# A change to a kernel

A Trainium2 kernel in Tile. Each change is traced through the code before it is run; then its result is given, and at the end why.

## The inputs

From the reference program:

~~~python
D_MODEL = 1024
BATCH = 1
SEQ = 512
DEPTH = 1
DEC_BATCH = 8
DEC_SEQ = 4
PAST_LEN = 512
PAGE_SIZE = 128
D_MIX = D_MODEL
H_ATT = 4
ATT_DQ = 64
ATT_KDIM = 2 * ATT_DQ
ATT_DV = D_MIX // 2 // H_ATT
H_ML = 4
ML_DH = D_MIX // 2 // H_ML
FFN_DIM = 2816
NUM_BUCKETS = 32
MAX_DISTANCE = 128
Q_BLOCK = 128
MLSTM_CHUNK = 64
EPS = 1e-6
D_IN = H_ATT * (2 * ATT_KDIM + ATT_DV) + 4 * H_ML * ML_DH + 2 * H_ML
kernel_name = 'hymba_diffattn_mlstm_macaron_step'
_drawn_inputs = setup_inputs
def setup_inputs(seed: int = 0) -> dict:
    key = jax.random.key(seed)
    ks = jax.random.split(key, 24)
    n_pages = PAST_LEN // PAGE_SIZE
    n_used = DEC_BATCH * n_pages
    n_phys = n_used + n_used // 4
    def nrm(k, shape, s):
        return jax.random.normal(k, shape, jnp.float32) * s
    x_prompt = nrm(ks[0], (BATCH, SEQ, D_MODEL), 1.0)
    x_sample = nrm(ks[1], (DEC_BATCH, DEC_SEQ, D_MODEL), 1.0)
    cache_k = nrm(ks[2], (DEPTH, n_phys, PAGE_SIZE, H_ATT, ATT_KDIM), 1.0)
    cache_v = nrm(ks[3], (DEPTH, n_phys, PAGE_SIZE, H_ATT, ATT_DV), 1.0)
    state_C = nrm(ks[4], (DEPTH, DEC_BATCH, H_ML, ML_DH, ML_DH), 0.1)
    state_n = nrm(ks[5], (DEPTH, DEC_BATCH, H_ML, ML_DH), 0.1)
    state_m = nrm(ks[6], (DEPTH, DEC_BATCH, H_ML), 1.0)
    page_table = jax.random.permutation(ks[7], n_phys)[:n_used].reshape(DEC_BATCH, n_pages).astype(jnp.int32)
    rel_bias = nrm(ks[8], (NUM_BUCKETS, H_ATT), 0.5)
    norm_gains = 1.0 + nrm(ks[9], (DEPTH, 6, D_MODEL), 0.05)
    ffn_w_gate = nrm(ks[10], (DEPTH, 2, D_MODEL, FFN_DIM), D_MODEL ** -0.5)
    ffn_w_up = nrm(ks[11], (DEPTH, 2, D_MODEL, FFN_DIM), D_MODEL ** -0.5)
    ffn_w_down = nrm(ks[12], (DEPTH, 2, FFN_DIM, D_MODEL), FFN_DIM ** -0.5)
    w_in = nrm(ks[13], (DEPTH, D_MODEL, D_IN), D_MODEL ** -0.5)
    b_i = nrm(ks[14], (DEPTH, 1, H_ML), 0.1)
    b_f = jnp.linspace(3.0, 6.0, H_ML, dtype=jnp.float32)[None, None, :] + nrm(ks[15], (DEPTH, 1, H_ML), 0.1)
    b_gates = jnp.concatenate([b_i, b_f], axis=1)
    lam_q = nrm(ks[16], (DEPTH, 2, ATT_DQ), 0.1)
    lam_k = nrm(ks[17], (DEPTH, 2, ATT_DQ), 0.1)
    attn_norm = 1.0 + nrm(ks[18], (DEPTH, ATT_DV), 0.05)
    mlstm_norm = 1.0 + nrm(ks[19], (DEPTH, ML_DH), 0.05)
    w_out = nrm(ks[20], (DEPTH, D_MIX, D_MODEL), D_MIX ** -0.5)
    return {'x_prompt': x_prompt, 'x_sample': x_sample, 'cache_k': cache_k, 'cache_v': cache_v,
            'state_C': state_C, 'state_n': state_n, 'state_m': state_m, 'page_table': page_table,
            'rel_bias': rel_bias, 'norm_gains': norm_gains, 'ffn_w_gate': ffn_w_gate, 'ffn_w_up': ffn_w_up,
            'ffn_w_down': ffn_w_down, 'w_in': w_in, 'b_gates': b_gates, 'lam_q': lam_q, 'lam_k': lam_k,
            'attn_norm': attn_norm, 'mlstm_norm': mlstm_norm, 'w_out': w_out}
def setup_inputs(seed=0):
    import zlib
    import numpy as np
    out = dict(_drawn_inputs(seed))
    spreads = {}
    factors = {'lam_q': 8.0, 'lam_k': 15.978, 'mlstm_norm': 2.971, 'attn_norm': 3.76}
    for name, (base, spread) in spreads.items():
        noise = np.random.default_rng([zlib.crc32(name.encode()), seed]).standard_normal(out[name].shape)
        drawn = base * np.exp(spread * noise) if base else spread * noise
        out[name] = __import__('jax').numpy.asarray(drawn.astype(out[name].dtype))
    for name, factor in factors.items():
        out[name] = (out[name] * factor).astype(out[name].dtype)
    return out
~~~

## The kernel

This version passes the check below. Parts that the changes do not touch are left out, as marked.

~~~python
import math
from contextlib import ExitStack
import numpy as np
import concourse.bass as bass
import concourse.tile as tile
from concourse import mybir
from concourse.bass import IndirectOffsetOnAxis
F32 = mybir.dt.float32
F32R = mybir.dt.float32r
I32 = mybir.dt.int32
AF = mybir.ActivationFunctionType
ALU = mybir.AluOpType
# ... lines 13 to 19 left out
T = SEQ + NS
HA = T // 2
# ... lines 22 to 30 left out
KT = D // 128
KF = FFN // 128
BAND = slice(128 - NS, 128)
WK = 4
PLAIN = 4
KEEP = 16
OWN = KF - KEEP
KH = KEEP // 2
# ... lines 39 to 77 left out
def _constants():
# ... lines 79 to 89 left out
    hh = np.arange(H)
    mix.add("dmask", (ch[:, None] == hh[None, :]) & cv[:, None])
# ... lines 92 to 107 left out
    su.add("delta", np.repeat(hh[:, None] == hh[None, :], NS, axis=1))
# ... lines 109 to 147 left out
    while gens:
        gens = [g for g in gens if next(g, StopIteration) is not StopIteration]
class _Halves:
    def __init__(self, *tiles):
        self.tiles = tiles
    def __getitem__(self, key):
        p, k, *c = key
        if isinstance(k, slice):
            a, b = k.indices(KT)[:2]
            assert a // WK == (b - 1) // WK
            k, i = slice(a % WK, a % WK + b - a), a // WK
        else:
            k, i = k % WK, k // WK
        return self.tiles[i][(p, k, *c)]
class _Builder:
    def __init__(self, tc, ins, outs, ctx):
        self.tc = tc
        self.nc = tc.nc
        self.i = ins
        self.o = outs
        self.ctx = ctx
        self.cb, self.cm, self.cs = _constants()
    def cols(self, half):
        return slice(0, HA) if half == 0 else slice(HA, T)
    def hw(self, half):
        return HA if half == 0 else HB
    def load_raw(self, src, cols):
        nk = src.shape[1]
        t = self.raw.tile([128, 8, 256], F32, name="raw")
        self.nc.sync.dma_start(out=t[:, 0:nk, 0:cols], in_=src)
        return t
    def split(self, raw, nk, c0, pool=None, step=WK, into=None, r0=0):
        wh, wl = into or self.w_tiles(pool)
        w = []
        for k0 in range(0, nk, step):
            n = min(step, nk - k0)
            r = slice(r0 + k0, r0 + k0 + n)
            self.parts(raw[:, k0:k0 + n, c0:c0 + 128], wh[:, r], wl[:, r])
            w += [(wh[:, k, :], wl[:, k, :]) for k in range(r.start, r.stop)]
        return w
    def parts(self, src, high, low):
        self.nc.scalar.copy(out=high, in_=src)
        self.nc.vector.tensor_tensor(out=low, in0=src, in1=high.bitcast(F32), op=ALU.subtract)
    def w_tiles(self, pool=None):
        return [(pool or self.wt).tile([128, KT, 128], F32R, name=name) for name in ("wh", "wl")]
    def mm3(self, ps, w, xh, xl, k0, first, last):
        nc = self.nc
        for k, (wh, wl) in enumerate(w):
            st = first and k == 0
            sp = k0 + k == last - 1
            nc.tensor.matmul(ps, lhsT=wh, rhs=xh(k0 + k), start=st, stop=False)
            nc.tensor.matmul(ps, lhsT=wh, rhs=xl(k0 + k), start=False, stop=False)
            self.last_mm = nc.tensor.matmul(ps, lhsT=wl, rhs=xh(k0 + k), start=False, stop=sp).ins
            yield
    def mmh(self, ps, w, hs, half):
        hh, hl = hs[half][:2]
        return self.mm3(ps, w, lambda k: hh[:, k, :], lambda k: hl[:, k, :], 0, True, KT)
    def acc_tile(self, half):
        return self.acc.tile([128, 512], F32, name="acc")[:, 0:self.hw(half)]
    def smp_tile(self, half):
        return self.smp.tile([128, 512], F32, name="smp")[:, 0:self.hw(half)]
    def ps_tile(self):
        return self.aux.tile([128, 512], F32, name="aux")
    def table(self):
        self.tc.keep_in_program_order(self.nc.scalar.preload_act_table_set("natural_log_exp_and_others"))
    def rstd_act(self, src, dim, out):
        nc = self.nc
        n = out.shape[0]
        nc.scalar.activation(out=out, in_=src, func=AF.Ln, scale=1.0 / dim, bias=self.eps[0:n, 0:1])
        nc.scalar.activation(out=out, in_=out, func=AF.Exp, scale=-0.5)
    def rstd(self, ss, n, out):
        ps = self.ps_tile()
        self.nc.tensor.matmul(ps[:, 0:n], lhsT=self.ones, rhs=ss, start=True, stop=True)
        self.rstd_act(ps[:, 0:n], D, out)
    def h_tiles(self, half, ffn=False):
        n = self.hw(half)
        pool, name = (self.ha, "ha") if ffn else (self.h8, "h8")
        return [pool.tile([128, KT, HA], F32R, name=name)[:, :, 0:n] for _ in range(2)]
    def h_high(self, half, k, gi, hh, xk=None):
        xk = self.X[:, k, self.cols(half)] if xk is None else xk
# ... lines 228 to 235 stand in the diff
        ss = self.tmp.tile([128, HA], F32, name="ssp%d" % half, bufs=1)[:, 0:n]
        for k in range(KT):
            if k == 0:
                sq = ss
            elif adder and half:
                sq = self.tmp.tile([128, HA], F32, name="sqe", bufs=4)[:, 0:n]
            else:
                sq = self.tmp.tile([128, HA], F32, name="sq", bufs=3)[:, 0:n]
            nc.scalar.activation(out=sq, in_=self.X[:, k, self.cols(half)], func=AF.Square)
            if k:
                eng = adder if adder and (half == 0 or k < 5) else nc.vector
                eng.tensor_tensor(out=ss, in0=ss, in1=sq, op=ALU.add)
            yield
        hs[half] = (*hs[half][:2], ss, None)
    def rs(self, hs, half):
        hh, hl, ss, r = hs[half]
        if r is None:
            if hs[1 - half][3] is None:
                self.r = self.rp.tile([128, T], F32, name="r")
            r = self.r[:, self.cols(half)]
            self.rstd(ss, self.hw(half), r)
            hs[half] = (hh, hl, ss, r)
        return r
    def post_tiles(self, pool, name):
        self.yt = [pool.tile([128, KT, HA], F32, name=name)[:, :, 0:self.hw(half)] for half in range(2)]
        self.ssp = [self.tmp.tile([128, HA], F32, name="ssp%d" % half, bufs=1)[:, 0:self.hw(half)] for half in range(2)]
    def post_evac(self, ps, m, half, gi, first, add=False, minus=False):
        nc = self.nc
        if add:
            y = self.yt[half][:, m, :]
            nc.vector.tensor_tensor(out=y, in0=ps, in1=y, op=ALU.add)
            ps = y
        g = (self.minus if minus else self.gain)[:, gi * KT + m:gi * KT + m + 1]
        ss = self.ssp[half]
        sq = ss if first else self.tmp.tile([128, HA], F32, name="sqe", bufs=4)[:, 0:self.hw(half)]
        nc.scalar.activation(out=sq, in_=ps, func=AF.Square)
        if not first:
            nc.vector.tensor_tensor(out=ss, in0=ss, in1=sq, op=ALU.add)
        self.last_evac = nc.scalar.activation(out=self.yt[half][:, m, :], in_=ps, func=AF.Copy, scale=g).ins
    def bridge_rstd(self, half):
        r = self.tmp.tile([128, HA], F32, name="rpost", bufs=1)[:, 0:self.hw(half)]
        self.rstd(self.ssp[half], self.hw(half), r)
        return r
    def bridge(self, half, r, gi, hs):
        nc = self.nc
# ... lines 281 to 297 stand in the diff
        _run(self.h_sums(hs, half))
        yield
    def ffn_views(self, li):
        return [self.i[n][0, li].rearrange("(k p) m -> p k m", p=128)
                for n in ("ffn_w_gate", "ffn_w_up", "ffn_w_down")]
    def ffn_first(self, li, between=None, lead=None):
        raws = lead or [self.raw.tile([128, 8, 256], F32, name="raw") for _ in range(2)]
        for sub in range(2):
            cs = slice(sub * 128, sub * 128 + 128)
            n = WK if sub == 0 and between else KT
            for k0 in range(0, KT, n):
                for t, w in zip(raws, self.ffn_views(li)):
                    if lead is not None and sub == k0 == 0 and t is raws[0]:
                        continue
                    self.nc.sync.dma_start(out=t[:, k0:k0 + n, cs], in_=w[:, k0:k0 + n, cs])
                    if between and sub and t is raws[0]:
                        between()
        return raws
    def ffn_weights(self, li, first=None, skip=0):
        wg, wu, _ = self.ffn_views(li)
        for mc in range(PLAIN // 2):
            cs = slice(mc * 256, mc * 256 + 256)
            if mc == 0:
                rg, ru = first or self.ffn_first(li)
            else:
                rg = self.load_raw(wg[:, :, cs], 256)
                ru = self.h8.tile([128, 8, 256], F32, name="h8")
                self.nc.sync.dma_start(out=ru, in_=wu[:, :, cs])
            for sub in range(2):
                for r in (rg, ru):
                    if skip:
                        skip -= 1
                    else:
                        yield self.split(r, KT, sub * 128, step=KT)
    def u_tiles(self, li, ctx):
        return ctx.enter_context(self.tc.tile_pool(name="u%d" % li, bufs=1))
    def right_parts(self, gi, place, pool):
        nc = self.nc
        n = place[:, 0:KT]
        def scaled(k0):
            for k in range(k0, k0 + WK):
                nc.vector.scalar_tensor_tensor(out=n[:, k, :], in0=self.X[:, k, :],
                                               scalar=self.minus[:, gi * KT + k:gi * KT + k + 1], in1=self.r,
                                               op0=ALU.mult, op1=ALU.mult)
        scaled(0)
        yield
        h8 = self.h8, "h8"
        places = {p: [(pool, "t")] if p in (1, 5, 6) else [h8] for p in PRODUCTS}
        quarters = [tuple(n[:, k:k + WK, c:c + HALF] for k in (0, WK) for c in (0, HALF))]
        making = self.factors(places, quarters, PRODUCTS)
        for _ in range(2):
            next(making)
            yield
        scaled(WK)
        yield from making
    def factors(self, places, ns, order):
        nc = self.nc
        self.t = t = {p: [] for p in order}
        def less(out, x, y):
            nc.vector.tensor_tensor(out=out, in0=x, in1=y, op=ALU.subtract)
        def neither(out, x, y):
            nc.vector.scalar_tensor_tensor(out=out, in0=x, scalar=-1.0, in1=y, op0=ALU.mult, op1=ALU.subtract)
        for p in order:
            for i, (n11, n12, n21, n22) in enumerate(ns):
                if p == 5:
                    less(n11, n11, n12)
                elif p == 6:
                    neither(n11, n22, n11)
                elif p == 7:
                    less(n12, n22, n12)
                elif p == 4:
                    neither(n21, n21, n11)
                pool, name = places[p][i]
                x = pool.tile([128, 2, WK, HALF], F32R, name=name)
                t[p].append(x)
                self.parts({1: n11, 5: n11, 6: n11, 2: n21, 7: n12, 3: n22, 4: n21}[p], x[:, 0], x[:, 1])
                yield
    def seven(self, ps, p, w, cs=slice(0, 128), first=False, last=False):
        nc = self.nc
        wh, wl = w
        n = WK * len(self.t[p])
        for k in range(n):
            high, low = (self.t[p][k // WK][:, a, k % WK, :] for a in range(2))
# ... lines 381 to 383 left out
            nc.tensor.matmul(ps, lhsT=wh[:, k, cs], rhs=low, start=False, stop=False, skip_group_check=True)
            self.last_mm = nc.tensor.matmul(ps, lhsT=wl[:, k, cs], rhs=high, start=False, stop=sp,
                                            skip_group_check=True).ins
# ... lines 387 to 445 left out
    def ffn(self, li, hs, ws, gpre, gpost, finish, before=None, u=None, lead=None, done=None):
# ... lines 447 to 451 left out
        with ExitStack() as ctx:
            own = u if u is not None else self.u_tiles(li, ctx)
# ... lines 454 to 525 left out
            factors = ctx.enter_context(tc.tile_pool(name="t%d" % li, bufs=3))
            place = own.tile([128, 2 * OWN, T], F32, name="u")
# ... lines 528 to 531 left out
            def raws(m):
                if m == PLAIN:
                    g = place[:, KT:2 * OWN].rearrange("p k t -> p (k t)")[:, 0:2048].rearrange("p (k m) -> p k m", k=KT)
                else:
                    g = self.raw.tile([128, 8, 256], F32, name="raw")
# ... lines 537 to 567 left out
            def put(m, uu):
                i = 2 * (m - KEEP)
                if i == 0:
                    self.own = own.tile([128, 2 * OWN, T], F32R, name="u")
                s = self.own[:, i:i + 4].rearrange("p (a b) t -> p a b t", a=2)
# ... lines 573 to 576 left out
            self.down(li, ns, rows, factors, ctx.enter_context(tc.tile_pool(name="late%d" % li, bufs=2)), xd, gpost,
                      finish)
    def down(self, li, ns, rows, factors, late, xd, gpost, finish):
        nc, tc = self.nc, self.tc
        wd = self.ffn_views(li)[2]
        t, h8 = (factors, "t"), (self.h8, "h8")
        self.table()
        self.post_tiles(self.h8, "h8")
# ... lines 585 to 592 left out
        def raw(a, up, n=KH, pool=None):
            ts = []
            for j in range(2):
                x = pool(j) if pool else self.raw.tile([128, 8, 256], F32, name="raw")
                nc.sync.dma_start(out=x[:, 0:n], in_=rows_of(a, j, up, n))
                ts.append(x)
            return ts
        def more(ts, j, a, up):
            nc.gpsimd.dma_start(out=ts[j], in_=rows_of(a, j, up), accum_op=ALU.add)
        def parted(ts, i, n=KH):
            w = self.w_tiles()
            self.parts(ts[i // 2][:, 0:n, i % 2 * 128:i % 2 * 128 + 128], *(x[:, 0:n] for x in w))
            return w
        def plain(ps, w, half, k0, n, first, last):
            sl = halves[half]
            wh, wl = w
            for k in range(k0, k0 + n):
                h, low = (x[:, sl] for x in rows[KEEP + k])
                nc.tensor.matmul(ps, lhsT=wh[:, k, :], rhs=h, start=first and k == k0, stop=False, skip_group_check=True)
                nc.tensor.matmul(ps, lhsT=wh[:, k, :], rhs=low, start=False, stop=False, skip_group_check=True)
                self.last_mm = nc.tensor.matmul(ps, lhsT=wl[:, k, :], rhs=h, start=False,
                                                stop=last and k == k0 + n - 1, skip_group_check=True).ins
        u = raw(2, 1, OWN)
        g0 = raw(0, 0, KH, lambda j: self.x_tile(j, (128, KH, 256)))
        sums = raw(0, 1, KH, lambda j: late.tile([128, KH, 256], F32, name="late%d" % li))
        for j in range(2):
            more(sums, j, 1, 1)
        lead = [(i, 1, [0, 1]) for i in range(4)] + [(i, 0, [0]) for i in range(4)]
        held = []
        def close():
            i, up, hs, w, ps = held.pop(0)
            for half, p in zip(hs, ps):
                plain(p, w, half, OWN - 2, 2, False, True)
                nc.scalar.activation(out=y[half][:, 4 * up + i, :], in_=p, func=AF.Copy, scale=-1.0 if up else 1.0)
        for i, up, hs in lead:
            if i == 0 and not up:
                u = raw(2, 0, OWN)
            w = parted(u, i, OWN)
            ps = [self.ps_tile()[:, 0:HALF] if (i + half) % 2 else self.acc_tile(0) for half in hs]
            for half, p in zip(hs, ps):
                plain(p, w, half, 0, OWN - 2, True, False)
            held.append((i, up, hs, w, ps))
            if len(held) > 1:
                close()
            if i < 2 and up:
                _take(making, 2)
        close()
        g1 = raw(1, 0)
        a = []
        left = {5: sums, 1: g0, 6: sums, 2: g1, 7: g0}
        for p in DOWN:
            if p == 7:
                u1 = raw(1, 1)
                left[4] = u1
            for i in range(4):
                w = parted(left[p], i)
                if p == 1:
                    a.append(self.acc_tile(0) if i < 3 else self.smp_tile(0))
                ps = self.ps_tile()[:, 0:HALF] if p in (5, 2) else a[i]
                if i % 2 and p in (5, 6):
                    more(sums, i // 2, p - 5, 0)
                if i % 2 and p == 6:
                    more(g0, i // 2, 0, 1)
                self.seven(ps, p, w, first=p in (5, 1, 2), last=p in (5, 2, 4))
                m0, m1 = y[0][:, i, :], y[1][:, i, :]
                if p == 5:
                    nc.scalar.copy(out=m1, in_=ps)
                    x = y[1][:, 4 + i, :]
                    nc.vector.tensor_tensor(out=x, in0=ps, in1=x, op=ALU.add)
                elif p == 1:
                    nc.vector.tensor_tensor(out=m0, in0=ps, in1=m0, op=ALU.add)
                elif p == 6:
                    nc.vector.tensor_tensor(out=m1, in0=ps, in1=m1, op=ALU.add)
                elif p == 2:
                    self.post_evac(ps, i, 0, gpost, i == 0, add=True)
                elif p == 7:
                    self.post_evac(ps, 4 + i, 1, gpost, i == 0, add=True, minus=True)
                else:
                    self.post_evac(ps, 4 + i, 0, gpost, False, add=True, minus=True)
                if p != 5 and i < 2:
                    next(making)
            if p == 7:
                self.X = _Halves(self.x_tile(0), self.x_tile(1))
                for k in range(0, KT, WK):
                    nc.gpsimd.dma_start(out=self.X[:, k:k + WK], in_=xd[:, k:k + WK])
        _run(making)
# ... lines 679 to 689 stand in the diff
        hs = [None, None]
        ws = (weights, [])
        def steps():
            r = self.bridge_rstd(0)
            yield
            yield from self.bridge(0, r, gi, hs)
            ws[1].append(next(weights))
            with self.tc.issue_after(self.last_evac):
                ws[1].extend(next(weights) for _ in range(take - 1))
            yield
            with self.tc.issue_after(self.last_mm):
                r = self.bridge_rstd(1)
            _run(self.bridge(1, r, gi, hs))
            yield
        return hs, ws, steps()
    def memory(self):
        nc, tc, ec = self.nc, self.tc, self.ctx.enter_context
        self.per = ec(tc.tile_pool(name="per", bufs=1))
        self.h8 = ec(tc.tile_pool(name="h8", bufs=4))
        self.raw = ec(tc.tile_pool(name="raw", bufs=2))
        self.wt = ec(tc.tile_pool(name="wt", bufs=3))
        self.tmp = ec(tc.tile_pool(name="tmp", bufs=2))
        self.rp = ec(tc.tile_pool(name="rp", bufs=1))
        self.acc = ec(tc.tile_pool(name="accp", bufs=3, space=PSUM))
        self.aux = ec(tc.tile_pool(name="auxp", bufs=3, space=PSUM))
        self.smp = ec(tc.tile_pool(name="smpp", bufs=2, space=PSUM))
        per = self.per
        self.xp = ec(tc.tile_pool(name="xp", bufs=1))
        self.X = _Halves(self.x_tile(0), self.x_tile(1))
        self.base = per.tile([128, self.cb.w], F32, name="base")
        self.ident = self.base[:, 0:128]
        self.gain = per.tile([128, 48], F32, name="gain")
        self.minus = per.tile([128, 48], F32, name="minus")
        self.ones = per.tile([128, 128], F32, name="ones")
        nc.vector.memset(self.ones, 1.0)
        self.eps = per.tile([128, 1], F32, name="eps")
        nc.vector.memset(self.eps, EPS)
    def x_tile(self, i, shape=(128, WK, T), dtype=F32):
        return self.xp.tile(list(shape), dtype, name="X%d" % i)
    def setup(self):
        nc = self.nc
        order = self.tc.manual_schedule(engines={mybir.EngineType.PE})
        order.__enter__()
        self.table()
        xp = self.i["x_prompt"][0]
        xs = self.i["x_sample"].rearrange("b t d -> (b t) d")
        early = self.tc.tile_pool(name="early", bufs=1)
        pool = early.__enter__()
        xt = pool.tile([128, 6, D], F32, name="xt")
        gt = pool.tile([48, 128], F32, name="gt")
        nc.scalar.dma_start(out=self.base, in_=self.i["c_base"])
        nc.scalar.dma_start(out=gt, in_=self.i["norm_gains"][0].rearrange("g (k p) -> (g k) p", p=128))
        raws = [self.raw.tile([128, 8, 256], F32, name="raw") for _ in range(2)]
        nc.scalar.dma_start(out=raws[0][:, 0:WK, 0:128], in_=self.ffn_views(0)[0][:, 0:WK, 0:128])
        for kk in range(2):
            cs = slice(kk * 512, kk * 512 + 512)
            for b, (t0, n) in enumerate(BLOCKS[0]):
                nc.sync.dma_start(out=xt[0:n, b, cs], in_=xp[t0:t0 + n, cs])
        def second():
            for b, (t0, n) in enumerate(BLOCKS[1]):
                n0 = max(0, min(t0 + n, SEQ) - t0)
                if n0:
                    nc.sync.dma_start(out=xt[0:n0, 3 + b, :], in_=xp[t0:t0 + n0, :])
                if n0 < n:
                    nc.sync.dma_start(out=xt[n0:n, 3 + b, :], in_=xs[t0 + n0 - SEQ:t0 + n - SEQ, :])
        first = self.ffn_first(0, second, raws)
        gp = self.smp.tile([128, 512], F32, name="smp")
        for _ in range(WARM):
            nc.tensor.matmul(gp[:, 0:128], lhsT=self.ones, rhs=self.ones, start=True, stop=True)
        gp = self.ps_tile()
        nc.tensor.transpose(gp[:, 0:48], gt, self.ident[0:48, 0:48])
        nc.vector.tensor_copy(out=self.gain, in_=gp[:, 0:48])
        for gi in (1, 5):
            s = self.gain[:, gi * KT:(gi + 1) * KT]
            nc.vector.tensor_scalar_mul(s, s, 0.5)
        nc.gpsimd.tensor_scalar_mul(self.minus, self.gain, -1.0)
        hs = [self.h_tiles(half, True) for half in range(2)]
        xps = {}
        def turn(half, k):
            c0 = half * HA
# ... lines 770 to 774 left out
        def parts(half, k):
            hh, hl = hs[half][:2]
            self.h_high(half, k, 0, hh, xps[half, k])
            self.h_low(half, k, 0, hh, hl, xps[half, k])
# ... lines 779 to 781 left out
        def sums(*halves):
            _run(*(squares[half] for half in halves))
        w = [[], [], []]
        ps = self.acc_tile(0), self.smp_tile(0), self.smp_tile(0)
        products = [self.mmh(*a, hs, 0) for a in zip(ps, w)]
        parted = {}
        def split(a, k0):
            if a not in parted:
                parted[a] = self.w_tiles()
            w[a].extend(self.split(first[a % 2][:, k0:], WK, a // 2 * 128, into=parted[a], r0=k0))
        def step(a, n):
            _take(products[a], n)
        jobs = {"t": turn, "h": parts, "w": split, "m": step, "s": sums, "q": lambda a: next(squares[a]),
# ... lines 795 to 811 left out
        ps = self.ps_tile()
# ... lines 813 to 860 left out
        ps = self.ps_tile()
# ... lines 862 to 873 left out
    def bias_new(self, mp):
# ... lines 875 to 878 left out
        for g in range(2):
            self.nc.vector.tensor_tensor(out=self.sbnew[:, g, :].rearrange("p (b t) -> p b t", b=NB), in0=nm[:, g],
                                         in1=self.shift[:, 128:128 + NT].unsqueeze(1).to_broadcast([128, NB, NT]), op=ALU.add)
# ... lines 882 to 885 left out
        raw = self.rp.tile([128, 8, 8], F32, name="raw_gates")
        nc.sync.dma_start(out=raw, in_=win[:, :, 28 * 128:28 * 128 + 8])
        w = []
        wh = self.wt.tile([128, KT, 128], F32R, name="wh")
# ... lines 890 to 898 left out
    def mm_gates(self, ps, w, hs, half):
        nc = self.nc
        hh, hl = hs[half][:2]
        for k, (high, both) in enumerate(w):
            for i in range(2) if k == 0 else (1, 0):
                if i == 0:
                    nc.tensor.matmul(ps[0:100], lhsT=both, rhs=hh[:, k, :], start=k == 0, stop=k == KT - 1)
                else:
                    nc.tensor.matmul(ps[0:36], lhsT=high, rhs=hl[:, k, :], start=False, stop=False)
# ... lines 908 to 910 left out
    def gates(self, mp, gk, ig, lf):
# ... lines 912 to 924 left out
        nc.vector.scalar_tensor_tensor(out=lf, in0=lf, scalar=0.0, in1=e, op0=ALU.min, op1=ALU.subtract)
# ... lines 926 to 949 left out
        nc.vector.tensor_tensor(out=row_r, in0=b, in1=m, op=ALU.subtract)
        nc.vector.tensor_copy(out=w[:, 0:128], in_=row_r[:, 0:128])
        nc.vector.tensor_tensor(out=w[:, 128:512].rearrange("h (c t) -> h c t", c=3),
                                in0=row_r[:, 128:512].rearrange("h (c t) -> h c t", c=3),
                                in1=m[:, 0:384].rearrange("h (c t) -> h c t", c=3)[:, :, 127:128].to_broadcast([H, 3, 128]),
                                op=ALU.add)
        nc.vector.tensor_tensor(out=w[:, S].rearrange("h (b t) -> h b t", b=NB),
                                in0=row_r[:, S].rearrange("h (b t) -> h b t", b=NB),
                                in1=m0.unsqueeze(2).to_broadcast([H, NB, NT]), op=ALU.add)
# ... lines 959 to 961 left out
        nc.vector.tensor_tensor(out=ce[0:4], in0=ig, in1=b, op=ALU.subtract)
# ... lines 963 to 965 left out
        for a, row in enumerate((row_r, w)):
            nc.scalar.copy(out=self.rw[0:4, a, :], in_=row[:, 0:SEQ])
            nc.vector.tensor_tensor(out=self.rw[32:36, a, :], in0=row[:, 0:SEQ], in1=self.rw[0:4, a, :].bitcast(F32),
                                    op=ALU.subtract)
# ... lines 970 to 974 left out
        ps = self.ps_tile()
# ... lines 976 to 989 left out
        for a, row in enumerate((row_r[:, S], w[:, S])):
            nc.vector.tensor_tensor(out=ex[:, a], in0=dl, in1=row.unsqueeze(1).to_broadcast([H, H, NS]), op=ALU.mult)
# ... lines 992 to 998 left out
        ps = self.ps_tile()
# ... lines 1000 to 1006 left out
        nc.vector.tensor_tensor(out=ds, in0=ps[0:NS, 0:128].rearrange("p (h t) -> p h t", h=H),
                                in1=cs.unsqueeze(2).to_broadcast([NS, H, NS]), op=ALU.add)
        nc.vector.tensor_tensor(out=ds, in0=ds, in1=self.scv("mask32").unsqueeze(1).to_broadcast([NS, H, NS]), op=ALU.add)
# ... lines 1010 to 1013 left out
        nc.vector.tensor_tensor(out=wl_, in0=ds, in1=self.scv("lastm").unsqueeze(1).to_broadcast([NS, H, NS]), op=ALU.mult)
# ... lines 1015 to 1018 left out
        ps = self.ps_tile()
# ... lines 1020 to 1026 left out
        ps = self.acc_tile(half)
# ... lines 1028 to 1037 left out
        for half in range(2):
# ... lines 1039 to 1042 left out
        ps = self.ps_tile()
# ... lines 1044 to 1048 left out
        ps = self.ps_tile()
# ... lines 1050 to 1074 left out
    def key_parts(self, k):
        nc = self.nc
        self.ks = [self.pg.tile([128, 528], F32R, name="cs", bufs=2)[:, 0:SEQ] for _ in range(2)]
        for c, kc in enumerate(self.ks):
            own, other = self.comp(c)
            nc.scalar.copy(out=kc[own], in_=k[own, 0:SEQ])
            nc.vector.tensor_tensor(out=kc[other], in0=k[own, 0:SEQ], in1=kc[own].bitcast(F32), op=ALU.subtract)
    def query_parts(self, q):
        nc = self.nc
        self.qt = qt = self.pg.tile([128, 4, 128], F32R, name="vb", bufs=1)
        for c in range(2):
            own, other = self.comp(c)
            for rows in (own, other):
                nc.scalar.copy(out=qt[rows, c, :], in_=q[own])
            for rows in (own, other):
                nc.vector.tensor_tensor(out=qt[rows, 2 + c, :], in0=q[own], in1=qt[own, c, :].bitcast(F32),
                                        op=ALU.subtract)
    def attn_block(self, h, qb, q, k, vt):
# ... lines 1093 to 1101 left out
        for c in range(2):
# ... lines 1103 to 1109 left out
            if f:
                nc.vector.tensor_tensor_reduce(L[:, 0:f], ps[:, 0:f], strip[:, 0:1].to_broadcast([128, f]), 1.0, -3.0e38,
# ... lines 1112 to 1128 left out
        ps = self.ps_tile()
# ... lines 1130 to 1144 left out
    def attn_samples(self):
# ... lines 1146 to 1158 left out
        for g in range(2):
# ... lines 1160 to 1207 left out
            nc.vector.tensor_tensor_reduce(Ls[:, 0:f], lg[:, 0:f], self.sbias[:, 0:1].to_broadcast([128, f]), 1.0, -3.0e38,
# ... lines 1209 to 1271 left out
    def ml_head(self, h, q, k, v):
# ... lines 1273 to 1280 left out
        nc.vector.tensor_tensor(out=E, in0=br.rearrange("p (c t) -> p c t", c=4),
                                in1=self.mcv("tri").unsqueeze(1).to_broadcast([128, 4, 128]), op=ALU.add)
# ... lines 1283 to 1294 left out
        ps = self.ps_tile()
# ... lines 1296 to 1335 left out
    def ml_state(self):
        nc = self.nc
        sC = self.i["state_C"][0]
        for h in range(H):
            for q2 in range(2):
                C = self.pg.tile([128, 4, 132], F32, name="cs", bufs=2)
                nc.gpsimd.dma_start(out=C[:, :, 0:128], in_=sC[4 * q2:4 * q2 + 4, h].rearrange("b d e -> d b e"))
                nc.gpsimd.tensor_copy(out=C[:, :, 128:130],
                                      in_=self.ncol[:, 16 * q2:16 * q2 + 16].rearrange("p (b h) -> p b h", h=H)[:, :, h:h + 1].to_broadcast([128, 4, 2]))
                yield C
    def ml_sample_head(self, h):
# ... lines 1347 to 1353 left out
        ps = self.ps_tile()
# ... lines 1355 to 1366 left out
        nc.vector.tensor_tensor(out=kr[b1], in0=ks, in1=kr[b0].bitcast(F32), op=ALU.subtract)
        for b in (b0, b1):
            nc.scalar.copy(out=vr[b], in_=vs[:, 0:128])
        nc.vector.tensor_tensor(out=vr[b2], in0=vs[:, 0:128], in1=vr[b0].bitcast(F32), op=ALU.subtract)
# ... lines 1371 to 1391 left out
        for q2 in range(2):
            C = ahead[q2]
            vb = self.pg.tile([128, 4, 128], F32R, name="vb", bufs=1)
            nc.vector.tensor_tensor(out=vb, in0=vr.bitcast(F32).unsqueeze(1).to_broadcast([128, 4, 128]),
                                    in1=maskb[:, 4 * q2:4 * q2 + 4].unsqueeze(2).to_broadcast([128, 4, 128]), op=ALU.mult)
# ... lines 1397 to 1404 left out
        ps = self.ps_tile()
# ... lines 1406 to 1415 left out
        ps = self.ps_tile()
# ... lines 1417 to 1428 left out
        ps = self.acc_tile(half)
# ... lines 1430 to 1444 left out
    def mix(self, hs, ws, gpost, finish, before):
# ... lines 1446 to 1460 left out
        with ExitStack() as ctx:
            ec = ctx.enter_context
# ... lines 1463 to 1471 left out
            def run(g, steps=1, marks=()):
                for _ in g:
                    with ExitStack() as after:
                        for ins in marks:
                            after.enter_context(tc.issue_after(ins))
# ... lines 1477 to 1480 left out
            with gkp as gk:
# ... lines 1482 to 1487 left out
                def gate_rows(ps, half):
                    r, sl = self.rs(hs, half), self.cols(half)
                    low = self.tmp.tile([128, HA], F32, name="sqe", bufs=4)[0:36, 0:self.hw(half)]
                    nc.scalar.copy(out=low, in_=ps[64:100])
                    nc.vector.tensor_tensor(out=low, in0=ps[0:36], in1=low, op=ALU.add)
                    nc.vector.tensor_tensor(out=ig[:, sl], in0=low[0:4], in1=r[0:4, :], op=ALU.mult)
                    nc.vector.tensor_tensor(out=lf[:, sl], in0=low[32:36], in1=r[32:36, :], op=ALU.mult)
# ... lines 1495 to 1514 left out
                run(project((v, None), *((aq[h], asc) for h in range(1, 1 + NQ))), 2, (self.last_mm, mark.ins))
# ... lines 1516 to 1583 left out
            def mixed(half):
                a, b = self.h_tiles(half)
                for k in range(KT):
                    y = self.X[:, k, self.cols(half)]
                    nc.scalar.copy(out=a[:, k, :], in_=y)
                    nc.vector.tensor_tensor(out=b[:, k, :], in0=y, in1=a[:, k, :].bitcast(F32), op=ALU.subtract)
# ... lines 1590 to 1615 left out
        self.ha = self.ctx.enter_context(tc.tile_pool(name="ha1", bufs=4))
        with tc.tile_pool(name="wt2", bufs=KT - KEPT) as pool:
# ... lines 1618 to 1628 left out
    def final(self):
# ... lines 1630 to 1637 left out
        def plain(t0, n, x, kk):
            ps = self.ps_tile()
            for k in range(4):
                nc.tensor.transpose(ps[0:n, k * 128:k * 128 + 128], self.X[:, kk * 4 + k, t0:t0 + n], self.ident)
            nc.scalar.copy(out=x[0:n, kk * 512:kk * 512 + 512], in_=ps[0:n, :])
        def before():
            for t0, n, x in blocks[1]:
                for kk in range(2):
                    plain(t0, n, x, kk)
        def turn(i, kk, last):
# ... lines 1648 to 1650 left out
            elif i == 2 and kk == last // 4:
# ... lines 1652 to 1654 left out
            for k in sorted(range(kk * 4, kk * 4 + 4), key=lambda k: k == last):
                c = (k - kk * 4) * 128
                nc.tensor.transpose(ps[0:n, c:c + 128], self.yt[1][:, k, t0 - HA:t0 - HA + n], self.ident)
            return ps[0:n]
        def out(i, kk, ps, r):
            t0, n, x = blocks[1][i]
            cs = slice(kk * 512, kk * 512 + 512)
# ... lines 1662 to 1668 left out
        def store(i, kk):
            t0, n, x = blocks[1][i]
            cs = slice(kk * 512, kk * 512 + 512)
# ... lines 1672 to 1679 left out
        for k in range(0, KT, 4):
            xk = self.X[:, k:k + 4, 0:HA]
            yk = self.yt[0][:, k:k + 4, :]
            nc.vector.tensor_tensor(out=yk, in0=yk, in1=r.unsqueeze(1).to_broadcast([128, 4, HA]), op=ALU.mult)
            nc.vector.tensor_tensor(out=xk, in0=xk, in1=yk, op=ALU.add)
        yield
        yield
        for t0, n, x in blocks[0]:
            for kk in range(2):
                plain(t0, n, x, kk)
# ... lines 1690 to 1692 left out
        sums = self.acc.tile([128, 512], F32, name="acc")[:, 0:3]
        for i, (t0, n, _) in enumerate(blocks[1]):
            nc.tensor.matmul(sums[:, i:i + 1], lhsT=self.ssp[1][:, t0 - HA:t0 - HA + 128], rhs=self.ones[:, 0:1],
                             start=True, stop=True)
        self.rstd_act(sums, D, rt)
        last = 3
        order = (1 - last // 4, last // 4)
        with self.tc.manual_schedule(engines={mybir.EngineType.Activation}):
            for kk in order:
                out(0, kk, turn(0, kk, last), rt[:, 0:1])
            for kk in order:
                for i in (1, 2):
                    out(i, kk, turn(i, kk, last), rt[:, i:i + 1])
            for kk in order:
                for i in (2, 1, 0):
                    store(i, kk)
        yield
        yield
    def build(self):
        self.memory()
        hs2, ws2, fin = self.next_h(2, self.mix_weights(), 3)
        with ExitStack() as ctx:
            self.ha = ctx.enter_context(self.tc.tile_pool(name="ha0", bufs=4))
# ... lines 1716 to 1732 left out
def kernel(**inputs):
# ... lines 1734 to 1736 left out
    arrays, ins, outs = {}, {}, {}
# ... lines 1738 to 1740 left out
    for name, a in data.items():
        arrays[f"in_{name}_dram"] = a
        ins[name] = nc.dram_tensor(f"in_{name}_dram", a.shape, mybir.dt.from_np(a.dtype), kind="ExternalInput").ap()
    for i, (name, shape) in enumerate(_OUTS):
        outs[name] = nc.dram_tensor(f"out_{i}_dram", shape, F32, kind="ExternalOutput").ap()
    with tile.TileContext(nc) as tc:
        with ExitStack() as ctx:
            _Builder(tc, ins, outs, ctx).build()
    r = _run(nc, [arrays], core_ids=[0])
    return tuple(r.results[0][f"out_{i}_dram"] for i in range(len(_OUTS)))
~~~

## The check

Each version is built for the chip and then run in the instruction-level simulator with its race detector on. The run must end, and the outputs must be finite and agree with the reference within bounds. A version can fail by a data race, a semaphore race, a deadlock, NaN or inf, wrong values, a read of memory that it has not written, or a refusal by the build. The simulator fills memory that was never written with NaN and refuses most reads of bytes that still belong to an earlier tile. Tile gives a tile its slot at its first write; tiles of one tag take their slots in the order in which the code first writes them, while other ready work may be reordered; a deadlock over slots is found when the kernel is built.

## Change 1, to the kernel above

~~~diff
--- before.py
+++ after.py
@@ -228,8 +228,9 @@
         self.nc.scalar.activation(out=hh[:, k, :], in_=xk, func=AF.Copy, scale=self.gain[:, gi * KT + k:gi * KT + k + 1])
     def h_low(self, half, k, gi, hh, hl, xk=None):
         xk = self.X[:, k, self.cols(half)] if xk is None else xk
-        self.nc.vector.scalar_tensor_tensor(out=hl[:, k, :], in0=xk, scalar=self.gain[:, gi * KT + k:gi * KT + k + 1],
-                                            in1=hh[:, k, :].bitcast(F32), op0=ALU.mult, op1=ALU.subtract)
+        return self.nc.vector.scalar_tensor_tensor(out=hl[:, k, :], in0=xk,
+                                                   scalar=self.gain[:, gi * KT + k:gi * KT + k + 1],
+                                                   in1=hh[:, k, :].bitcast(F32), op0=ALU.mult, op1=ALU.subtract).ins
     def h_sums(self, hs, half, adder=None):
         nc = self.nc
         n = self.hw(half)
@@ -281,17 +282,21 @@
         yt = self.yt[half]
         n = self.hw(half)
         hh, hl = self.h_tiles(half, gi == 4)
+        low = None
         for k in range(0, KT + 2, 2):
             if k < KT:
                 xk = self.X[:, k:k + 2, self.cols(half)]
                 yk = yt[:, k:k + 2, :]
-                nc.vector.tensor_tensor(out=yk, in0=yk, in1=r.unsqueeze(1).to_broadcast([128, 2, n]), op=ALU.mult)
+                with ExitStack() as behind:
+                    if half and low:
+                        behind.enter_context(self.tc.issue_after(low))
+                    nc.vector.tensor_tensor(out=yk, in0=yk, in1=r.unsqueeze(1).to_broadcast([128, 2, n]), op=ALU.mult)
                 nc.vector.tensor_tensor(out=xk, in0=xk, in1=yk, op=ALU.add)
                 for kk in (k, k + 1):
                     self.h_high(half, kk, gi, hh)
             if k:
                 for kk in (k - 2, k - 1):
-                    self.h_low(half, kk, gi, hh, hl)
+                    low = self.h_low(half, kk, gi, hh, hl)
             if k < KT:
                 yield
         hs[half] = (hh, hl)
@@ -679,11 +684,11 @@
         u = raw(2, 0, OWN, None if li else lambda j: self.ha.tile([128, OWN, 256], F32, name="ha"))
         next(finish)
         for i in range(4):
-            w = parted(sums, i)
+            w, own = parted(sums, i), parted(u, i, OWN)
             ps = self.acc_tile(1)
             self.seven(ps, 3, w, first=True)
             _take(finish, A_STEPS * i // 3 - A_STEPS * max(0, i - 1) // 3)
-            plain(ps, parted(u, i, OWN), 1, 0, OWN, False, True)
+            plain(ps, own, 1, 0, OWN, False, True)
             self.post_evac(ps, i, 1, gpost, False, add=True)
         next(finish)
     def next_h(self, gi, weights, take):
~~~

### Trace

1. The diff, hunk by hunk.
   - `h_low` now returns the `.ins` of its VectorE `scalar_tensor_tensor`. Operands are unchanged: out `hl[:, k, :]`, in0 `xk`, in1 `hh`.
   - `bridge` gains `low`. For `half` 1 the multiply `yk = yk * r` is traced inside `issue_after(low)`. It touches `self.yt[half]`, and also `hh` and `hl`, whose tag is "h8" or "ha".
   - The last loop of `down` splits `u` right after `sums`, ahead of `seven` and `_take(finish, ...)`. It touches tags "wh" and "wl" of `self.wt` (bufs=3).

2. `h_low`. The `.ins` attribute is taken from `matmul` and `activation` results elsewhere, and `last_evac` and `last_mm` feed `issue_after` in the same way. `parts` in `setup` drops the return value. No operand moved, so this hunk alone changes nothing that runs.

3. `bridge`, loop by hand for half 1 (KT = 1024/128 = 8, so k = 0, 2, 4, 6, 8).
   - k=0: `low` is None, so no edge. Multiply, add and `h_high` 0 and 1 follow.
   - k=2: `low` is still None. Multiply, add, `h_high` 2 and 3, then `h_low` 0 and 1; `low` = `h_low` 1.
   - k=4: the multiply on `yt[:, 4:6]` gets an edge to `h_low` 1. Then `h_low` 2 and 3; `low` = `h_low` 3.
   - k=6: the multiply on `yt[:, 6:8]` gets an edge to `h_low` 3. Then `h_low` 4 and 5.
   - k=8: only `h_low` 6 and 7.

   Every edge points to an instruction traced earlier on the same engine, so the edges form no cycle among themselves. No data order is weakened either.

4. Question: can `h_low` 0 and 1 of half 1 run before the multiply of k=4? `h_low` 0 is the first write of `hl`, so it needs a slot. `hh, hl = self.h_tiles(half, gi == 4)` chooses the pool. In `build`, `self.next_h(2, self.mix_weights(), 3)` gives gi = 2, whose generator is named `fin`. With gi = 2, `ffn` is False and the tiles come from `self.h8`, name "h8". That pool is `tc.tile_pool(name="h8", bufs=4)`: four slots under one tag.

5. Who holds the four slots at that moment? `down` calls `self.post_tiles(self.h8, "h8")`, so `self.yt[0]` and `self.yt[1]` are two tiles of that same tag. Both are live through the loop: p == 5 writes `y[1]`, p == 1 writes `m0`, and `post_evac` writes both halves. `bridge(0, ...)` then makes `hh0` and `hl0`, two more. That makes 4 of 4: `yt[0]`, `yt[1]`, `hh0`, `hl0`. Any factor tile still in "h8" could only make this tighter.

6. Half 1 next. `hh1` is first written by `h_high` 0 at k=0. `yt[0]` has its last reader in bridge 0, at the add of k=6, so its slot becomes free and `hh1` takes it. Now the slots hold `hh1`, `yt[1]`, `hh0`, `hl0`. `hl1` is first written by `h_low` 0, traced at k=2, and needs one of the other three.

7. Can `yt[1]` give up its slot first? Its accessors include the multiplies and adds of k=4 and k=6, for `yk = yt[:, k:k + 2, :]` lies in that tile. A tile's release waits for all accessors. Before the change these multiplies did not depend on `h_low`, so the scheduler could run them ahead of the blocked `h_low` 0. Then `yt[1]` was freed and all the `h_low` followed.

8. After the change, the chain is:
   - the multiply of k=4 must come behind `h_low` 1 (`issue_after(low)`);
   - `h_low` 1 writes `hl1`, whose slot is requested at `h_low` 0;
   - that slot is `yt[1]`'s, released only after the multiply and add of k=4 and k=6.

   The multiply of k=4 waits for itself. This is a slot cycle.

9. Question: could `hh0` or `hl0` be freed instead, breaking the cycle? `next_h` returns `hs`, and `build` holds it as `hs2` beside `ws2`; `mix(self, hs, ws, ...)` takes both, and `mmh` reads `hs[half][:2]` for each projection. The call lines in `build` and the body of `project` are left out. The readers of `hh0` and `hl0` are the half-0 matmuls of all the projection weights, running through q, k, v of several heads and the gates. Weight tiles such as "wh" have 3 slots in `self.wt`, and a weight used for both halves is held until its half-1 matmul has read `hh1` and `hl1`. So half 0 could hardly run through all weights while `hl1` does not exist. Printed lines give no early last reader for `hh0` or `hl0`.

10. Question: could `yt[1]` sit in another slot family, or could the pool be larger at this point? The name passed to `post_tiles` is "h8" and `memory` makes the pool once with bufs=4. The tile shapes `[128, KT, HA]` and `[128, 2, WK, HALF]` share the tag, and slots are sized to the largest. No extra slot appears.

11. The other use, gi == 4. There `h_tiles(half, True)` takes `self.ha`, tag "ha", from `ha1` with bufs=4, while `yt` is made elsewhere. Two halves times two tiles fill four slots without needing any `yt` slot, on the printed lines. The same edge does no harm there, so the fault belongs to the gi = 2 path.

12. Last loop of `down`. For trip i, `wt` receives `sums` i and then `u` i, two of three slots per tag. Trip 0 fills slots 0 and 1; trip 1 takes slot 2 and reuses 0 once `seven` of trip 0 has ended; trip 3 likewise. `seven` starts the group on `self.acc_tile(1)` and `plain` closes it in the same order as before. The reads of `u` by `parted` come after `raw(2, 0, OWN, ...)`. The steps of `finish` taken in the loop now come after the split of `u` i rather than before it. No new wait closes a loop here.

13. Races and values: the added edges only add order, and the moved split writes the same bytes from the same raw tile. No PSUM bank gains a second open group, and no buffer grows.

14. Weighing. One fault was found, and it is fixed by tile counts rather than timing: on the gi = 2 bridge, half 1, the `hl` tile needs `yt[1]`'s slot, and the remaining reads of `yt[1]` are now ordered behind the first writes of `hl`. The scheduler should find nothing ready and report the slot deadlock at build. The remaining doubt lies in the left-out readers of `hh0` and `hl0`. The forecast is a deadlock.

Verdict before the run: it deadlocks (chance of passing: 6 in 100).

### Result

The version deadlocked.

~~~text
DeadlockException: Deadlock detected!
Tile X0_12086 (needed by I-12087, InstDMACopy from kernel.py::602) is waiting for a slot of tag 'X0' (without tag= or offset=, a tile's tag is its name) of pool 'xp' (bufs=1); all of that tag's slots are held by X0_3964.
Tile X1_12088 (needed by I-12089, InstDMACopy from kernel.py::602) is waiting for a slot of tag 'X1' (without tag= or offset=, a tile's tag is its name) of pool 'xp' (bufs=1); all of that tag's slots are held by X1_3965.
Tile raw_4859 (needed by I-4860, InstDMACopy from kernel.py::177) is waiting for a slot of tag 'raw' (without tag= or offset=, a tile's tag is its name) of pool 'raw' (bufs=2); all of that tag's slots are held by raw_4662, raw_4799.
Tile wh_4664 (needed by I-4666, InstTensorCopy from kernel.py::189) is waiting for a slot of tag 'wh' (without tag= or offset=, a tile's tag is its name) of pool 'wt' (bufs=3); all of that tag's slots are held by wh_4390, wh_4403, wh_4411.
Tile h8_4474 (needed by I-4483, InstTensorScalarPtr from kernel.py::231) is waiting for a slot of tag 'h8' (without tag= or offset=, a tile's tag is its name) of pool 'h8' (bufs=4); all of that tag's slots are held by h8_2989, h8_4204, h8_4205, h8_4473.
If the tiles on a line above must be live at the same time, raise bufs= for their tag or give some of them another tag.
  line 1751, in kernel: with tile.TileContext(nc) as tc:
~~~

## Trying a fix

Steps 7 and 8 found it: `h8_4474` is `hl1`, wanted by `h_low`; `h8_2989` is likely `yt[1]`, held by multiplies now queued behind that write. The repair must free those multiplies where `hl` shares "h8"; at `gi == 4` it takes "ha", so the edge stays there.

~~~diff
--- before.py
+++ after.py
@@ -289,5 +289,5 @@
                 yk = yt[:, k:k + 2, :]
                 with ExitStack() as behind:
-                    if half and low:
+                    if half and low and gi == 4:
                         behind.enter_context(self.tc.issue_after(low))
                     nc.vector.tensor_tensor(out=yk, in0=yk, in1=r.unsqueeze(1).to_broadcast([128, 2, n]), op=ALU.mult)
~~~

At gi = 2 the multiplies of half 1 can again run ahead of `h_low`, so `yt[1]` gives up its slot to `hl1`. The waits on "wh", "raw" and "X0" should go with it. The moved split stays. The remaining risk is the gi = 4 bridge: its `post_tiles` call is left out, and a `yt` in "ha" would repeat the cycle. Four slots for four tiles make that unlikely. Chance of passing: 86 in 100.

The patched version passed the check.

The run confirms that the edge at gi = 2 closed the cycle; the patched version was not run on a chip. The patch cures the fault and gives up the new order on the gi = 2 bridge. It keeps the edge at gi = 4 and the moved `parted(u, i, OWN)`. The forecast's doubt about `ha` rested on left-out lines; the run shows no cycle there. A fifth `h8` slot, space permitting, is another place; it was not tried.

## Why change 1 failed

The deciding rule has two parts: by the check's description a tile gets its slot at its first write, and a slot comes free only after the last accessor of the tile that holds it. Before the change nothing ordered the multiplies of half 1 behind `h_low`. With their adds they could overtake the waiting write and free the slot that it needed.

On a chip. The build stops while the instructions are being ordered, so no program exists and nothing reaches a chip.

The trace in hindsight. Steps 4 to 8 decided it and hold, and the four holders named in step 6 fit the message.

Step 9 left open whether half 0's `hh` and `hl` could be freed first, resting on left-out lines of `build` and `project`; the message shows four holders, two of them likely those tiles. Step 11 rested on the unprinted `post_tiles` call of `mix`; the patched version keeps the edge at gi = 4 and passes, so no cycle closes there. Step 12's slot numbers assume that the weights drawn by `finish` take none in between, which left-out lines would show. Even by that count "trip 3 likewise" is wrong: with slots reused in the order in which they fall free, trip 3 takes slots 0 and 1, not 2 and 0. The step's conclusion about the moved `parted(u, i, OWN)` agrees with the patched version, which keeps that move.

To carry over. When an ordering edge such as `issue_after` is added, list which tiles the earlier instruction must first obtain and which slots are held by tiles that the later one, or work behind it, still uses; if every slot that could serve the earlier one waits for such a use, the edge closes a cycle.
